# A change to a kernel

A Trainium2 kernel in raw Bass. Each change is traced through the code before it is run; then its result is given, and at the end why.

## The inputs

From the reference program:

~~~python
D_MODEL = 2048
BATCH = 1
SEQ = 256
DEPTH = 1
D_MIX = D_MODEL
SSD_WIDTH = D_MIX // 2
ATT_WIDTH = D_MIX - SSD_WIDTH
SSD_HEAD_DIM = 64
SSD_HEADS = SSD_WIDTH // SSD_HEAD_DIM
SSD_GROUPS = 2
SSD_STATE = 128
SSD_CHUNK = 128
CONV_WIDTH = 4
CONV_CH = SSD_WIDTH + 2 * SSD_GROUPS * SSD_STATE
ATT_HEAD_DIM = 64
ATT_HEADS = ATT_WIDTH // ATT_HEAD_DIM
ATT_KV_HEADS = 4
ATT_GROUP = ATT_HEADS // ATT_KV_HEADS
KV_WIDTH = ATT_KV_HEADS * ATT_HEAD_DIM
CMP_BLOCK = 32
CMP_STRIDE = 16
CMP_HIDDEN = 256
SEL_BLOCK = 64
N_SELECT = 16
WINDOW = 512
Q_BLOCK = 128
N_BRANCH = 3
ROPE_THETA = 500000.0
ROPE_DIM = ATT_HEAD_DIM // 4
D_FF = -((-8 * D_MODEL) // (3 * 256)) * 256
NORM_EPS = 1e-6
NEG_INF = -1e30
FORCE_SCORE = 1e4
IN_WIDTHS = (SSD_WIDTH, CONV_CH, SSD_HEADS, ATT_WIDTH, KV_WIDTH, KV_WIDTH, KV_WIDTH, KV_WIDTH, KV_WIDTH, KV_WIDTH, ATT_HEADS * N_BRANCH)
D_IN = sum(IN_WIDTHS)
A_HEAD_DIM = 128
A_WIDTH = D_MODEL // 2
A_HEADS = A_WIDTH // A_HEAD_DIM
A_CHUNK = 64
def setup_inputs(seed=0):
    out = dict(first_inputs(seed))
    for name, value in second_inputs(seed + 1).items():
        if name != "x":
            out[name + "_2"] = value
    return out
def setup_inputs(seed=0):
    import zlib
    import numpy as np
    out = dict(_drawn_inputs(seed))
    spreads = {}
    factors = {'conv_b': 3.892,
     'cmp_pe_k': 8.0,
     'b_fox_f_2': 6.386,
     'hgrn_norm_w_2': 6.011,
     'norm_mix_post_2': 3.464,
     'norm_ffn_pre_2': 3.327,
     'norm_ffn_post_2': 4.973}
    for name, (base, spread) in spreads.items():
        noise = np.random.default_rng([zlib.crc32(name.encode()), seed]).standard_normal(out[name].shape)
        drawn = base * np.exp(spread * noise) if base else spread * noise
        out[name] = jnp.asarray(drawn.astype(out[name].dtype))
    for name, factor in factors.items():
        out[name] = (out[name] * factor).astype(out[name].dtype)
    return out
~~~

## The kernel

This version passes the check below. Parts that the changes do not touch are left out, as marked.

~~~python
import numpy as np
import concourse.bass as bass
from concourse import mybir
from contextlib import ExitStack
P = 128
D = 2048
T = 256
KT = D // P
CH = 512
FF = 5632
NCH = FF // CH
GROUPS = [(0, 4), (4, 8), (8, 11)]
# ... lines 13 to 16 left out
LEVELS = [64, 32, 16, 8, 4, 2, 1]
# ... lines 18 to 29 left out
class Engine:
    def __init__(self, sem):
        self.sem, self.n, self.queue, self.seen = sem, 0, [], {}
    def do(self, fn, inc=True):
# ... lines 34 to 36 left out
    def wait(self, *marks):
        for m in marks:
            if m is not None and self.seen.get(m[0].name, 0) < m[1]:
                self.seen[m[0].name] = m[1]
                self.queue.append((m, None))
    def last(self):
        return (self.sem, self.n) if self.n else None
    def play(self, eng):
        for fn, inc in self.queue:
            if inc is None:
                eng.wait_ge(fn[0], fn[1])
            else:
                ins = fn(eng)
                if inc:
                    ins.then_inc(self.sem, 1)
def build(nc, ins, out, tap=None):
    F = mybir.dt.float32
# ... lines 54 to 58 left out
    MUL, ADD, SUB, MAX, MIN = ALU.mult, ALU.add, ALU.subtract, ALU.max, ALU.min
    ctx = ExitStack()
    with ctx:
        def sb(name, shape, dt=F):
            return ctx.enter_context(nc.sbuf_tensor(name, shape, dt))
        def sem(name):
            return ctx.enter_context(nc.semaphore(name))
        raw = sb("raw", [P, NRAW, 1024])
        whi = sb("whi", [P, NSPL, 1024], R)
        wlo = sb("wlo", [P, NSPL, 1024], R)
        xhi = sb("xhi", [P, KT, T], R)
        xlo = sb("xlo", [P, KT, T], R)
        h = sb("h", [P, 2, D])
        scr = sb("scr", [P, 2, D])
# ... lines 73 to 78 stand in the diff
        hhi = sb("hhi", [P, KT, T], R)
        hlo = sb("hlo", [P, KT, T], R)
        ps = ctx.enter_context(nc.psum_tensor("ps", [P, 8, 512], F))
        def C(name, rows=P):
            o, w = OFF[name]
            return cst[0:rows, o:o + w]
        V = Engine(sem("s_dve"))
        A = Engine(sem("s_act"))
        E = Engine(sem("s_pe"))
        S = Engine(sem("s_sp"))
# ... lines 89 to 95 left out
        def W_(o, *shape):
            n = int(np.prod(shape))
            ap = W[:, o:o + n]
            if len(shape) == 2:
                return ap.rearrange("p (a b) -> p a b", a=shape[0])
            if len(shape) == 3:
                return ap.rearrange("p (a b c) -> p a b c", a=shape[0], b=shape[1])
            if len(shape) == 4:
                return ap.rearrange("p (a b c d) -> p a b c d", a=shape[0], b=shape[1], c=shape[2])
            return ap
# ... lines 106 to 116 left out
        def act(o, i, f=ACT.Copy, w=(), own=True, **kw):
            A.wait(*w)
            if own:
                A.wait(A.last())
            return A.do(lambda e: e.activation(o, i, f, **kw))
        def tt(o, a, b, op, w=(), own=True):
            V.wait(*w)
            if own:
                V.wait(V.last())
            return V.do(lambda e: e.tensor_tensor(o, a, b, op))
        def ts(o, a, s1, s2, op0, op1=None, w=()):
            V.wait(*w, V.last())
            if op1 is None:
                return V.do(lambda e: e.tensor_scalar(o, a, s1, None, op0))
            return V.do(lambda e: e.tensor_scalar(o, a, s1, s2, op0, op1))
# ... lines 132 to 137 left out
        def vcopy(o, a, w=()):
            V.wait(*w, V.last())
            return V.do(lambda e: e.tensor_copy(o, a))
        def mm(o, l, r, start=True, stop=True, inc=False, w=(), skip=False):
            E.wait(*w)
            return E.do(lambda e: e.matmul(o, l, r, start=start, stop=stop, skip_group_check=skip), inc)
        def tp(o, i, inc=False, w=()):
            E.wait(*w)
            k = i.shape[0]
# ... lines 147 to 168 stand in the diff
            marks = [V.last(), A.last(), E.last()]
            for e in (V, A, E):
                e.wait(*marks)
        items = []
        def item(name, src, kind, ks, ncols, opnd="x", rawonly=False):
            items.append(dict(name=name, src=src, kind=kind, ks=ks, nc=ncols, op=opnd, raw=rawonly))
        def kpairs(a, b):
            return [[k, k + 1] for k in range(a, b, 2)]
        w_in1, w_n1, cmp1, w_outd, gu1, dn1 = (ins[n] for n in ("w_in1", "w_n1", "cmp1", "w_out1", "gu1", "dn1"))
        names = ["k", "q0", "q1", "v", "c", "x0", "x1", "x2", "z0", "z1"]
        kinds = dict(k="feat", q="feat", v="tok", c="feat", x="feat", z="tok")
# ... lines 180 to 186 stand in the diff
        for c in range(4):
            item(f"1oa{c}", w_outd[c][4:8], "tok", kpairs(0, 8), CH, "h")
        for c in range(4):
            item(f"1os{c}", w_outd[c][0:4], "tok", kpairs(8, 16), CH, "h")
        def ffn_items(b, gu, dn):
            for g, (c0, c1) in enumerate(GROUPS):
                for c in range(c0, c1):
                    item(f"{b}fg{c}", gu[0][c], "tok", kpairs(0, KT), CH)
                    item(f"{b}fu{c}", gu[1][c], "tok", kpairs(0, KT), CH)
                for c in range(4):
                    item(f"{b}fd{g}_{c}", dn[c][2 * c0:2 * c1], "tok", kpairs(0, 4 * (c1 - c0)), CH, "h")
        ffn_items(1, gu1, dn1)
        w_in2 = ins["w_in2"]
        names = (["af0", "af1", "aq0", "aq1", "ai0", "ai1", "ag0", "ag1", "bq0", "bq1", "bk0", "bk1", "bv0", "bv1"]
                 + [f"ga{c}" for c in range(4)] + [f"gb{c}" for c in range(4)])
# ... lines 202 to 208 stand in the diff
            item(f"2ub{c}", ins["w_up"][1][c], "tok", kpairs(8, 16), CH)
        for c in range(4):
            item(f"2o{c}", ins["w_o"][c], "tok", kpairs(0, KT), CH, "h")
        ffn_items(2, ins["gu2"], ins["dn2"])
        units = []
        for it in items:
            it["first"] = len(units)
            for u, ks in enumerate(it["ks"]):
                units.append(dict(item=it, u=u, ks=ks, src=it["src"][u], n=len(ks) * it["nc"]))
        state = dict(dma=0, split=0, nraw={})
        def pump_dma(upto=10 ** 9):
            while state["dma"] < min(len(units), upto):
# ... lines 221 to 228 left out
                S.queue.append((lambda e, u=u, slot=slot: e.dma_start(raw[:, slot, 0:u["n"]], u["src"]).then_inc(s_raw[slot], 16), False))
# ... lines 230 to 232 left out
        def pump_split(upto):
            while state["split"] <= min(upto, len(units) - 1):
# ... lines 235 to 245 left out
                lo = tt(wlo[:, s, 0:n], raw[:, r, 0:n], whi[:, s, 0:n].bitcast(F), SUB, w=(hi, split_free[s]), own=False)
# ... lines 247 to 253 left out
        later = []
        def due(n):
            for t in [t for t in later if t[0] <= n]:
                later.remove(t)
                t[1]()
        pe_units = [0]
        pair_at = [0]
        held = []
        def run_item(it, evac, defer=False):
# ... lines 263 to 265 left out
            hi_t, lo_t = opnds[it["op"]]
            nU = len(it["ks"])
            ncol = it["nc"]
            for ui in range(nU):
# ... lines 270 to 272 left out
                pump_dma()
                if ui == 0:
                    E.wait(*pair_free[pair])
                if it["raw"]:
                    E.wait(u["landed"])
# ... lines 278 to 288 stand in the diff
                    E.wait(u["hi"])
                    s = u["slot"]
                    wh = whi[:, s, 0:u["n"]].rearrange("p (k n) -> p k n", n=ncol)
                    wl = wlo[:, s, 0:u["n"]].rearrange("p (k n) -> p k n", n=ncol)
                    nk = len(u["ks"])
                    for kk, k in enumerate(u["ks"]):
# ... lines 295 to 301 stand in the diff
                                xl_ = lo_t[:, k, tb * 128:tb * 128 + 128]
                                mm(o, xl_, wh[:, kk, :], start=f0, stop=False)
                                mm(o, xh_, wh[:, kk, :], start=False, stop=False)
                                last = mm(o, xh_, wl[:, kk, :], start=False, stop=l0, w=(u["lo"],),
                                          inc=(kk == nk - 1 and tb == 1))
                        else:
                            for ct in range(4):
                                o = banks[ct // 2][:, (ct % 2) * 256:(ct % 2) * 256 + 256]
                                wh_ = wh[:, kk, ct * 128:ct * 128 + 128]
                                wl_ = wl[:, kk, ct * 128:ct * 128 + 128]
                                mm(o, wh_, hi_t[:, k, :], start=(f0 and ct % 2 == 0), stop=False, skip=True)
                                mm(o, wh_, lo_t[:, k, :], start=False, stop=False, skip=True)
                                last = mm(o, wl_, hi_t[:, k, :], start=False, stop=l0, skip=True, w=(u["lo"],),
                                          inc=(kk == nk - 1 and ct == 3))
                    split_free[s] = last
                pe_units[0] += 1
                if ui == nU - 1:
                    if defer:
                        def put_off(pair=pair, banks=banks, last=last):
                            pair_free[pair] = list(evac(it, banks, last))
                        held.append(put_off)
# ... lines 323 to 327 left out
        def run(names, evac, side=None, ratio=1, defer=False):
            for nm in names:
                it = items[item_at[0]]
                item_at[0] += 1
                assert it["name"] == nm, (it["name"], nm)
                for _ in run_item(it, evac, defer):
                    for _ in range(ratio):
                        if side is not None:
                            next(side, None)
# ... lines 337 to 347 left out
        def chain(*gens):
            for g in gens:
                yield from g
        junk = W_(WN - 512, 512)
        ones = C("OS")[:, 0:128]
        class Row:
            def __init__(self, width, chunks):
                self.width, self.parts, self.rs, self.m = width, small(2, chunks), small(2), None
            def add(self, tb, c, src, w):
                self.m = act(junk[:, 0:src.shape[1]], src, ACT.Square, accum_out=self.parts[:, tb, c:c + 1], w=w)
            def finish(self):
                p, r = self.parts, self.rs
# ... lines 360 to 362 left out
                else:
                    m = vcopy(r, p[:, :, 0], w=(m,))
                m = ts(r, r, 1.0 / self.width, EPS, MUL, ADD, w=(m,))
                m = act(r, r, ACT.Sqrt, w=(m,))
                self.m = vdo(lambda e: e.reciprocal(r, r), w=(m,))
# ... lines 368 to 382 stand in the diff
            A.wait(*prior)
            V.wait(*prior)
            if wcols is None:
                pv = pb.rearrange("p (a b) -> p a b", a=2)
                hi = act(hi_t[:, k:k + 2, :], pv, w=(m,), own=False)
                lo = tt(lo_t[:, k:k + 2, :], pv, hi_t[:, k:k + 2, :].bitcast(F), SUB, w=(hi,), own=False)
            else:
                for j in range(2):
                    hi = act(hi_t[:, k + j, :], pb[:, j * 256:j * 256 + 256], w=(m,), scale=wcols(k + j), own=False)
                for j in range(2):
                    lo = stt(lo_t[:, k + j, :], pb[:, j * 256:j * 256 + 256], wcols(k + j), hi_t[:, k + j, :].bitcast(F), MUL, SUB, w=(hi,))
            opnd_ready[dst][k] = opnd_ready[dst][k + 1] = (hi, lo)
            return (hi, lo)
        def tiles_T(dst, k, col, marks, wcols=None, prior=(), src=scr):
            b = B.get()
            pb = B.ap(b)
            for j in range(2):
                for tb in range(2):
                    m = tp(pb[:, j * 256 + tb * 128:j * 256 + tb * 128 + 128], src[:, tb, col + j * 128:col + j * 128 + 128],
                           inc=(j == 1 and tb == 1), w=marks)
            ms = evac_split(dst, k, pb, m, wcols, prior)
            B.put(b, *ms)
            return m
# ... lines 406 to 409 left out
        def load_bcw(i, marks):
            def go():
                S.wait(*marks)
                S.queue.append((lambda e: e.dma_start(bcw, ins["wb"][i]).then_inc(s_bc, 16), False))
# ... lines 414 to 417 left out
        def ffn(b, acc_first, row, done, side=None, before=()):
# ... lines 419 to 432 left out
                def transposes():
                    for j in range(0, 4, 2):
                        fst["h_free"] = tiles_T("h", 4 * (c - g0) + j, j * 128, (ms[-1],), prior=(fst.get("down"),), src=Hb)
                later.append((pe_units[0] + 2, transposes))
                return ms
            def ev_down(it, banks, last):
# ... lines 439 to 442 left out
                for tb in range(2):
# ... lines 444 to 446 left out
                    else:
                        ms.append(tt(o, o, banks[tb], ADD, w=(last, A.last() if g == 1 and not acc_first else None)))
# ... lines 449 to 451 left out
            for g, (c0, c1) in enumerate(GROUPS):
                for c in range(c0, c1):
                    run([f"{b}fg{c}"], ev_gate, side)
                    run([f"{b}fu{c}"], ev_up)
                run([f"{b}fd{g}_{c}" for c in range(4)], ev_down)
        qf = W_(0, 8, T)
        qr = W_(2048, 8, T)
        kr = W_(4096, 4, T)
        vt = W_(5120, 2, CH)
        xT = W_(6144, 12, T)
        sz = W_(9216, 2, 1024)
        kraw = W_(11264, 4, T)
        ckv = W_(12288, 4, T)
        flat = W_(13312, 2, 16, 60)
        hid = W_(15232, 2, 2, 60)
        hrep = W_(15472, 2, 240)
        BD = W_(15952, 2, CH)
        SX = W_(16976, 512)
# ... lines 470 to 475 stand in the diff
        flat_ready = []
        gs = small(2, 48)
        dt = small(2, 16)
        aa = small(2, 16)
        zsum = small(24, 4)
# ... lines 481 to 484 left out
        sp = [small(32) for _ in range(4)]
        ec = small(48)
        R1 = {}
        def ev_feat(dst, row, scale=None):
            def ev(it, banks, last):
                n = int(it["name"][-1]) if it["name"][-1].isdigit() else 0
                ms = []
                for b in range(2):
                    o = dst[:, n * 4 + 2 * b:n * 4 + 2 * b + 2, :]
                    pv = banks[b].rearrange("p (a b) -> p a b", a=2)
                    if scale is None:
                        ms.append(tt(o, pv, RB2, MUL, w=(last, R1["RB"])))
                    else:
                        ms.append(stt(o, pv, scale, RB2, MUL, MUL, w=(last, R1["RB"])))
                R1[it["name"]] = ms[-1]
                return ms
# ... lines 501 to 534 left out
        def attend(tasks):
# ... lines 536 to 538 left out
            for i in range(n + 4):
# ... lines 540 to 544 left out
                if 1 <= i < n + 1:
# ... lines 546 to 556 left out
                    A.wait(V.last(), pm_free[i % 2])
# ... lines 558 to 565 left out
                if 3 <= i < n + 3:
# ... lines 567 to 570 left out
                    E.wait(t["pt"])
# ... lines 572 to 586 left out
        def attention1():
            E.wait(R1["rope"], R1["1v"])
# ... lines 589 to 632 left out
        def compressed():
# ... lines 634 to 657 left out
            for tb in range(2):
# ... lines 659 to 688 left out
                for gp in range(2):
                    mt = tp(pb[0:120, gp * 128:gp * 128 + 128], PMs[0][:, gp * 120:gp * 120 + 120], inc=(gp == 1), w=(m,))
# ... lines 691 to 693 left out
                for gp in range(2):
# ... lines 695 to 699 left out
                    B.put(b, m2)
                    tt(att_o(tb, gp), att_o(tb, gp), rt, ADD, w=(m2,))
                yield
        def flatten():
            pes = [C("pek"), C("pev")]
            for kv in range(2):
                for par in range(2):
                    p0 = par * 64
                    for jp in range(2):
                        for q in range(2):
                            for hq in range(2):
                                src = ckv[p0:p0 + 64, kv * 2 + hq, :].rearrange("p (i j) -> p i j", j=16)
                                c0 = (2 * hq + par) * 15
                                o = flat[jp * 64:jp * 64 + 64, kv, 8 * q:8 * q + 8, c0:c0 + 15]
                                i_ = src[:, q:q + 15, jp:16:2].rearrange("p i j -> p j i")
                                pe = pes[kv][p0:p0 + 64, 16 * q + jp:16 * q + 16:2].unsqueeze(2).to_broadcast([64, 8, 15])
                                m = tt(o, i_, pe, ADD, w=(R1["1c"],), own=False)
                    if kv == 1 and par == 1:
                        flat_ready.append(m)
# ... lines 719 to 735 stand in the diff
            e = act(ec[:, 0:16], C("alog"), ACT.Exp)
            m = ts(ec[:, 0:16], ec[:, 0:16], -1.0, None, MUL, w=(e,))
            tt(aa, dt, bc(ec[:, 0:16], 1, [P, 2, 16]), MUL, w=(m,))
            R1["1g"] = V.last()
            R1["1ga"] = A.last()
            return ms
        def ev_conv(it, banks, last):
# ... lines 743 to 745 left out
            for b in range(2):
                ms.append(tt(CT[:, 2 * b:2 * b + 2, :], banks[b].rearrange("p (a b) -> p a b", a=2), RB2, MUL,
                             w=(last, R1["RB"], R1.get("tap0"))))
            first = [None] * 4
            def taps(j):
# ... lines 751 to 754 left out
                if j > 0:
                    t = n * 4 + j - 1
                    o = xT[:, t, :]
                    for q in range(1, 4):
                        m = stt(o[:, q:T], CT[:, j - 1, 0:T - q], cw[:, t * 4 + 3 - q:t * 4 + 4 - q], o[:, q:T], MUL, ADD, w=(first[j - 1],))
                    if j == 4:
                        R1["taps", n] = m
            for j in range(5):
                later.append((pe_units[0] + 1 + j, lambda j=j: taps(j)))
            return ms
        def ev_z(it, banks, last):
            n = int(it["name"][-1])
            ms = [act(sz[:, tb, n * 512:n * 512 + 512], banks[tb], ACT.Silu, w=(last, rowA.m), scale=rowA.rs[:, tb:tb + 1]) for tb in range(2)]
# ... lines 768 to 772 left out
        xe = W_(15360, 1024)
        st = W_(16384, 2, 512)
        cbm = W_(17408, 4, 128)
        UA = W_(17920, 2, 4, 128)
        EE = W_(18944, 2, 4, 128)
# ... lines 778 to 796 stand in the diff
                    b = B.get()
                    pb = B.ap(b)
                    for j in range(4):
                        m = tp(pb[:, j * 128:j * 128 + 128], xT[:, 4 * q + j, tb * 128:tb * 128 + 128], inc=(j == 3), w=(R1["1x2"],))
                    a = act(xs[:, tb, q * 512:q * 512 + 512], pb, w=(m,))
                    B.put(b, a)
                yield
            b = B.get()
            pb = B.ap(b)
            for g in range(2):
                m = tp(pb[:, g * 128:g * 128 + 128], xT[:, 8 + g, 0:128], inc=(g == 1))
            mb = act(Bt, pb[:, 0:256], w=(m,))
            B.put(b, mb)
# ... lines 810 to 812 left out
            b = B.get()
            pb = B.ap(b)
            mm(pb[:, 0:16], C("OS")[:, 128:256], aa[:, 0, :], w=(R1["1g"],))
            m = mm(pb[:, 16:32], C("U"), aa[:, 1, :], inc=True)
            m = act(ec[:, 16:48], pb[:, 0:32], ACT.Exp, w=(m,))
            B.put(b, m)
# ... lines 819 to 824 stand in the diff
                m = mm(pb, Bt[:, g * 128:g * 128 + 128], xe[:, g * 512:g * 512 + 512], inc=True, w=(mxe, mb))
                a = act(st[:, g, :], pb, w=(m,))
                B.put(b, a)
            yield
            for g in range(2):
                b = B.get()
                pb = B.ap(b)
                m = mm(pb, xT[:, 10 + g, 128:256], st[:, g, :], inc=True, w=(a,))
                m = tt(ys[:, 1, g * 512:g * 512 + 512].rearrange("p (h d) -> p h d", h=8), pb.rearrange("p (h d) -> p h d", h=8),
                       bc(ec[:, 32 + 8 * g:40 + 8 * g], 2, [P, 8, 64]), MUL, w=(m,))
                B.put(b, m)
            b = B.get()
            pb = B.ap(b)
            for c in range(2):
                for g in range(2):
                    m = mm(pb[:, (2 * c + g) * 128:(2 * c + g) * 128 + 128], xT[:, 8 + g, c * 128:c * 128 + 128],
                           xT[:, 10 + g, c * 128:c * 128 + 128], inc=(c == 1 and g == 1))
            mcb = tt(cbm, pb.rearrange("p (a b) -> p a b", a=4), bc(C("U"), 1, [P, 4, 128]), MUL, w=(m,))
            B.put(b, mcb)
# ... lines 844 to 851 left out
            mu, seg, me, mk, va, obs = {}, {}, {}, {}, {}, {}
            for i in range(-1, n + 4):
# ... lines 854 to 858 left out
                if i >= 3 and i - 3 < n and part[i - 3][2] == 1:
                    g, c, _ = part[i - 3]
# ... lines 861 to 871 left out
                if 0 <= i - 1 < n:
                    g, c, _ = part[i - 1]
                    mk[i - 1] = tt(MM[:, (i - 1) % 2, :, :], EE[:, (i - 1) % 2, :, :], bc(cbm[:, 2 * c + g, :], 1, [P, 4, 128]), MUL,
                                   w=(me[i - 1], va.get(i - 3), mcb))
                if i + 1 < n:
                    g, c, hq = part[i + 1]
                    h0 = 8 * g + 4 * hq
# ... lines 879 to 894 left out
        aq = W_(S0, 8, T)
# ... lines 896 to 900 left out
        DD = W_(S0 + 9728, 4, T)
        QE = W_(S0 + 10752, 4, T)
# ... lines 903 to 906 left out
        def lower_bounds():
            l0, l1 = C("lb0"), C("lb1")
# ... lines 909 to 917 left out
            A.wait(m)
        def ev_af(it, banks, last):
# ... lines 920 to 927 left out
            for t in range(n * 4, n * 4 + 4):
                ts(ak[:, t, :], ak[:, t, :], lbt[:, 1, t:t + 1], None, MUL, w=(mk,))
                act(ab[:, t, :], ab[:, t, :], ACT.Ln, scale=lbt[:, 1, t:t + 1], bias=lbt[:, 0, t:t + 1], w=(mk,))
                V.wait(A.last())
# ... lines 932 to 935 left out
        def ev_t1024(dst, func=ACT.Copy):
            def ev(it, banks, last):
                n = int(it["name"][-1])
                ms = [act(dst[:, tb, n * 512:n * 512 + 512], banks[tb], func, w=(last, R1["rsB"]), scale=rsB[:, tb:tb + 1]) for tb in range(2)]
                R1[it["name"]] = ms[-1]
                return ms
            return ev
        def ev_ga(which):
            def ev(it, banks, last):
                n = int(it["name"][-1])
                ms = []
                for tb in range(2):
                    o = W[:, which * 4096 + n * 1024 + tb * 512:which * 4096 + n * 1024 + tb * 512 + 512]
                    ms.append(act(o, banks[tb], ACT.Sigmoid, w=(last, R1["rsB"], R1["fox"] if which else None), scale=rsB[:, tb:tb + 1]))
                R1[it["name"]] = ms[-1]
                return ms
            return ev
        rsB = small(2)
        gsil = scr[:, :, 1024:2048]
        def hgrn():
            E.wait(R1["2ai1"])
            for hg in range(2):
                h0 = 4 * hg
                vdo(lambda e: e.memset(AM, 0.0), w=(E.last(),))
                if hg == 0:
                    vdo(lambda e: e.memset(QE, 0.0))
                    vdo(lambda e: e.memset(KE, 0.0))
                seq = [0, 128] + LEVELS
                mE = None
                def decay(m_):
                    nb = T // (2 * m_)
                    bv = ab[:, h0:h0 + 4, :].rearrange("p h (n s m) -> p (h n) s m", s=2, m=m_)
                    dv = DD.rearrange("p h (n s m) -> p (h n) s m", s=2, m=m_)
                    anc = bv[:, :, 0, m_ - 1].unsqueeze(2).to_broadcast([P, 4 * nb, m_])
# ... lines 970 to 979 stand in the diff
                    ql, kl = (QE, KE) if m_ else (aq[:, h0:h0 + 4, :], ak[:, h0:h0 + 4, :])
                    if m_ == 128:
                        bs = [B.get()]
                        pb = B.ap(bs[0])
                        for r in range(4):
                            m = mm(pb[:, r * 128:r * 128 + 128], kl[:, r, 0:128], ql[:, r, 128:256], inc=(r == 3), w=(me,))
                    else:
                        bs = [B.get(), B.get()]
                        for c in range(2):
                            pb = B.ap(bs[c])
                            for r in range(4):
                                m = mm(pb[:, r * 128:r * 128 + 128], kl[:, r, c * 128:c * 128 + 128], ql[:, r, c * 128:c * 128 + 128],
                                       inc=(r == 3 and c == 1), w=(me,))
                    if li + 1 < len(seq):
# ... lines 994 to 1000 stand in the diff
                        lix = 0 if m_ == 0 else 1 + LEVELS.index(m_)
                        mask = C("lev")[:, lix * 128:lix * 128 + 128].bitcast(I32)
                        for c in range(2):
                            pb = B.ap(bs[c])
                            B.put(bs[c], vdo(lambda e, c=c, pb=pb, mask=mask: e.copy_predicated(
# ... lines 1006 to 1009 left out
                for c in range(2):
                    b = B.get()
                    bs.append(b)
                    pb = B.ap(b)
                    for r in range(4):
                        hd = h0 + r
                        o = pb[:, r * 128:r * 128 + 128]
                        m = mm(o, AM[:, 4 * c + r, :], ai[:, c, hd * 128:hd * 128 + 128], start=True, stop=(c == 0), w=(ma,),
                               inc=(r == 3 and c == 0))
                        if c == 1:
                            m = mm(o, A2[:, r, :], ai[:, 0, hd * 128:hd * 128 + 128], start=False, stop=True, inc=(r == 3))
                yield
                for c in range(2):
# ... lines 1023 to 1031 left out
                    o = scr[:, c, h0 * 128:h0 * 128 + 512].rearrange("p (h d) -> p h d", h=4)
                    B.put(bs[c], tt(o, pv, bc(t4, 2, [P, 4, 128]), MUL))
# ... lines 1034 to 1044 left out
        def ev_bf(it, banks, last):
            ms = []
            for tb in range(2):
                ms.append(stt(lf[:, tb, :], banks[tb][:, 0:8], rsB[:, tb:tb + 1], C("bfox"), MUL, ADD, w=(last, R1["rsB"])))
            l16 = lf.rearrange("p a b -> p (a b)")
            softplus(l16, l16, 16, w=(ms[-1],), neg=True)
            R1["2bf"] = V.last()
            return ms
# ... lines 1053 to 1058 stand in the diff
            V.wait(A.last())
            tasks = []
            def task(tb, h0, nh, first, lastt):
                Kn, nb = 128 * (tb + 1), tb + 1
                L0 = LU[:, 0, 0:nh, :]
                L1 = LU[:, 1, 0:nh, :]
                def scores(pb):
                    lu = tt(L0, bc(C("U"), 1, [P, nh, 128]), bc(lf[:, tb, h0:h0 + nh], 2, [P, nh, 128]), MUL, w=(E.last(), R1["2bf"]))
                    if tb:
                        lu = tt(L1, bc(ones, 1, [P, nh, 128]), bc(lf[:, 0, h0:h0 + nh], 2, [P, nh, 128]), MUL)
                    for r in range(nh):
                        o = pb[:, r * Kn:r * Kn + Kn]
                        mm(o, bq[:, h0 + r, tb * 128:tb * 128 + 128], bk[:, h0 + r, 0:Kn], start=True, stop=False)
                        if tb:
                            mm(o[:, 0:128], LU[:, 1, r, :], C("OS")[:, 128:256], start=False, stop=False, w=(lu,))
                        m = mm(o, LU[:, 0, r, :], C("OS")[:, 256 - Kn:256], start=False, stop=True, inc=(r == nh - 1), w=(lu,))
                    return m
                def values(po, pt):
                    for r in range(nh):
                        for kb in range(nb):
                            c = ((h0 + r) % 4) * 128
# ... lines 1080 to 1084 left out
                if lastt:
                    n0, hq = len(tasks) + 1 - 4 // nh, h0 // 4
                    def fin(po, pv):
                        w4 = wgt[:, 0:4].rearrange("p (a b) -> p a b", b=nh)
# ... lines 1089 to 1117 left out
            def transposes():
                for j in range(0, 4, 2):
                    tiles_T("h", 4 * n + j, n * 512 + j * 128, (R1[f"mg{n}"],), prior=(R1[f"mg{n}"],))
            later.append((pe_units[0] + 2, transposes))
            return ms
        def ev_acc(dst, add, row=None):
            def ev(it, banks, last):
                n = int(it["name"][-1])
                ms = []
                for tb in range(2):
                    o = dst[:, tb, n * 512:n * 512 + 512]
                    ms.append(tt(o, o, banks[tb], ADD, w=(last,)) if add else act(o, banks[tb], w=(last,)))
                    if row is not None:
                        row.add(tb, n, o, (ms[-1],))
                R1["acc"] = ms[-1]
                if add:
                    V.wait(ms[-1])
                return ms
# ... lines 1136 to 1144 left out
        def chunk_T(n, m, row, wname, src=h, delay=1, prior=None):
            def go():
                for tb in range(2):
                    row.add(tb, n, src[:, tb, n * 512:n * 512 + 512], (m,))
                for j in range(0, 4, 2):
                    tiles_T("x", 4 * n + j, n * 512 + j * 128, (m,), wcols=lambda k: C(wname)[:, k:k + 1] if isinstance(wname, str) else wname[:, k:k + 1],
                            prior=(prior or m,), src=src)
                if n == 3:
                    row.finish()
# ... lines 1154 to 1157 left out
        rowA, rowS, rowF, rowX, rowY, rowP, rowZ = Row(D, 4), Row(1024, 2), Row(D, 4), Row(D, 4), Row(D, 4), Row(D, 4), Row(D, 4)
# ... lines 1159 to 1163 left out
        def load(sem_, o, i):
            n_c[0] += 1
            S.queue.append((lambda e: e.dma_start(o, i).then_inc(sem_, 16), False))
# ... lines 1167 to 1175 left out
        for tb in range(2):
            load(s_x, h[:, tb, :], ins["x"][tb])
        load(s_k, cst[:, NPAR:], ins["cst"][:, NPAR:])
        A.wait((s_c, 16))
        V.wait((s_c, 16))
        def x_tiles(q):
            for k in range(4 * q, 4 * q + 4):
                w = C("anw")[:, k:k + 1]
                hi = act(xhi[:, k, :], xt[:, k, :], w=((s_xt[q], 16),), scale=w, own=False)
                lo = stt(xlo[:, k, :], xt[:, k, :], w, xhi[:, k, :].bitcast(F), MUL, SUB, w=(hi, (s_xt[q], 16)))
                opnd_ready["x"][k] = (hi, lo)
        def start_side():
# ... lines 1188 to 1192 left out
            x_tiles(3)
            for _ in range(6):
                yield
            for tb in range(2):
                for c in range(4):
# ... lines 1198 to 1208 stand in the diff
        next(side)
        run(["1k"], ev_feat(kraw, None), side, defer=True)
        run(["1q0"], ev_feat(qf, None), side)
        for _ in side:
            pass
# ... lines 1214 to 1220 stand in the diff
        run(["1x0"], ev_conv, side)
        run(["1mk", "1mv"], ev_cmp, att)
        def second():
            yield from att
            yield from compressed()
            yield from attention_T()
            yield from ssd()
# ... lines 1228 to 1238 stand in the diff
        def done1(c, m):
            chunk_T(c, m, rowX, fwn)
        A.wait(tt(fwn, C("fnl"), C("nmp"), MUL))
        ffn(1, True, rowF, done1, before=before)
        lower_bounds()
        def x2():
            yield
            V.wait(mb)
            for tb in range(2):
                for c in range(4):
                    o = h[:, tb, c * 512:c * 512 + 512]
                    m = stt(o, o, rowX.rs[:, tb:tb + 1], bcw[:, c * 512:c * 512 + 512], MUL, MUL, w=(rowX.m, E.last()))
                    rowZ.add(tb, c, o, (m,))
                    if c % 2:
                        yield
            m = rowZ.finish()
# ... lines 1255 to 1262 stand in the diff
        keep = nc.dram_tensor("keep", (P, 2 * D), F, kind="Internal").ap()
        ones256 = C("OS")[:, 0:1].to_broadcast([P, T])
        side = x2()
        run(["2af0"], ev_af, side, defer=True)
        run(["2af1"], ev_af, side)
        for _ in side:
            pass
        run(["2aq0", "2aq1"], ev_feat(aq, None))
        run(["2ai0", "2ai1"], ev_t1024(ai))
        V.wait((s_keep, 16))
        side = hgrn()
        run(["2ag0", "2ag1"], ev_t1024(gsil, ACT.Silu), side)
# ... lines 1275 to 1286 stand in the diff
            tiles_T("x", k, k * 128, (R1["oa"],), wcols=lambda kk: C("hnw"), prior=(xdone,))
        for k in range(8, 16, 2):
            R1["o_T"] = tiles_T("x", k, k * 128, (R1["fox"],), prior=(xdone,))
        S.wait(R1["o_T"])
        S.queue.append((lambda e: e.dma_start(h[:, :, :].rearrange("p a b -> p (a b)"), keep).then_inc(s_keep, 16), False))
        mb = load_bcw(1, [V.last(), A.last(), E.last()])
        run([f"2ua{c}" for c in range(4)], ev_ua)
        run([f"2ub{c}" for c in range(4)], ev_ub)
        before = (V.last(), A.last(), E.last())
        def ev_o(it, banks, last):
            c = int(it["name"][-1])
            ms = []
            for tb in range(2):
                rowY.add(tb, c, banks[tb], (last,))
                ms.append(tt(scr[:, tb, c * 512:c * 512 + 512], banks[tb], bcw[:, c * 512:c * 512 + 512], MUL, w=(rowY.m, mb)))
            return ms
        run([f"2o{c}" for c in range(4)], ev_o)
# ... lines 1304 to 1309 left out
        prior = E.last()
# ... lines 1311 to 1322 left out
        side = posts()
        next(side)
        ffn(2, False, rowP, done2, side=side, before=before)
        flush()
        rowG.finish()
        for c in range(4):
            for tb in range(2):
                S.wait(post(c, rowG, tb))
                S.queue.append((lambda e, tb=tb, c=c: e.dma_start(out[tb][:, c * 512:c * 512 + 512], h[:, tb, c * 512:c * 512 + 512]).then_inc(s_out, 16), False))
        S.wait((s_out, 16 * 8))
        assert item_at[0] == len(items) and state["dma"] == len(units)
        with nc.Block() as block:
            @block.sync
            def _(e):
                S.play(e)
            @block.scalar
            def _(e):
                A.play(e)
            @block.vector
            def _(e):
                V.play(e)
            @block.tensor
            def _(e):
                E.play(e)
def constants():
# ... lines 1348 to 1350 left out
    def put(name, a):
        o, w = OFF[name]
        c[:a.shape[0], o - NPAR:o - NPAR + w] = a.reshape(a.shape[0], -1)
# ... lines 1354 to 1399 left out
def kernel(**inputs):
# ... lines 1401 to 1404 left out
    z, xbc, dtr, q, kc, vc, ks, vs, kw, vw, gate = np.split(w, np.cumsum([1024, 1536, 16, 1024] + [256] * 6), axis=1)
# ... lines 1406 to 1409 left out
    aq, af, ai, ag, bq, bk, bv, bf, ga, gb = np.split(w2, np.cumsum([1024] * 7 + [8, 2048]), axis=1)
# ... lines 1411 to 1416 left out
        cols.append(np.concatenate([pe, pe], axis=0))
# ... lines 1418 to 1444 left out
    ins = {k[3:]: nc.dram_tensor(k, v.shape, mybir.dt.float32, kind="ExternalInput").ap() for k, v in arrays.items()}
# ... lines 1446 to 1449 left out
~~~

## The check

Each version is built for the chip and then run in the instruction-level simulator with its race detector on. The run must end, and the outputs must be finite and agree with the reference within bounds. A version can fail by a data race, a semaphore race, a deadlock, NaN or inf, wrong values, a read of memory that it has not written, or a refusal by the build. The simulator fills memory that was never written with NaN and refuses most reads of bytes that still belong to an earlier tile.

## Change 1, to the kernel above

~~~diff
--- before.py
+++ after.py
@@ -73,6 +73,7 @@
         cst = sb("cst", [P, NCST])
         sm = sb("sm", [P, 1280])
         RB = sb("RB", [P, T])
+        thin = sb("thin", [64, T])
         WN = (nc.sbuf_bytes_remaining // 4 - 64) // 2 * 2
         with nc.sbuf_tensor("W", [P, WN], F) as Wt:
             W = Wt
@@ -147,22 +148,15 @@
             return E.do(lambda e: e.transpose(o, i, C("ident")[0:k, 0:k]), inc)
         class Banks:
             def __init__(self):
-                self.free, self.busy, self.at = [[] for _ in range(4)], [False] * 4, 0
+                self.free, self.idle = [[] for _ in range(4)], [0, 1, 2, 3]
             def get(self):
-                for _ in range(4):
-                    i = self.at
-                    self.at = (self.at + 1) % 4
-                    if not self.busy[i]:
-                        break
-                else:
-                    raise AssertionError("no bank")
-                self.busy[i] = True
+                i = self.idle.pop(0)
                 E.wait(*self.free[i])
                 return i
             def ap(self, i):
                 return ps[:, 4 + i, :]
             def put(self, i, *marks):
-                self.busy[i] = False
+                self.idle.append(i)
                 self.free[i] = list(marks)
         B = Banks()
         def fence():
@@ -180,7 +174,7 @@
         for n, nm in enumerate(names):
             item("1" + nm, w_in1[n], kinds[nm[0]], kpairs(0, KT), CH)
             if nm == "v":
-                item("1g", w_n1, "tok", [list(range(KT))], 64)
+                item("1g", w_n1, "thin", [list(range(KT))], 64)
             if nm == "x0":
                 item("1mk", cmp1[0], "cmp", [list(range(4 * u, 4 * u + 4)) for u in range(4)], 256, rawonly=True)
                 item("1mv", cmp1[1], "cmp", [list(range(4 * u, 4 * u + 4)) for u in range(4)], 256, rawonly=True)
@@ -202,7 +196,7 @@
         for n, nm in enumerate(names):
             item("2" + nm, w_in2[n], "feat" if nm[:2] in ("af", "aq", "bq", "bk") else "tok", kpairs(0, KT), CH)
             if nm == "bv1":
-                item("2bf", ins["w_n2"], "tok", [list(range(KT))], 8)
+                item("2bf", ins["w_n2"], "thin", [list(range(KT))], 8)
         for c in range(4):
             item(f"2ua{c}", ins["w_up"][0][c], "tok", kpairs(0, 8), CH)
         for c in range(4):
@@ -278,11 +272,8 @@
                     w4 = raw[:, gi % NRAW, 0:u["n"]].rearrange("p (k n) -> p k n", n=ncol)
                     kv = 0 if it["name"] == "1mk" else 1
                     for kk, k in enumerate(u["ks"]):
-                        for ht in range(2):
-                            last = mm(banks[0][:, ht * 60:ht * 60 + 60], w4[:, kk, ht * 128:ht * 128 + 128],
-                                      flat[:, kv, k, :], start=(k == 0 and ht == 0), stop=(k == 15),
-                                      inc=(kk == len(u["ks"]) - 1 and ht == 1), skip=True,
-                                      w=flat_ready if kk == 0 else ())
+                        last = mm(banks[0][0:60, 0:256], flat[:, kv, k, :], w4[:, kk, :], start=(k == 0), stop=(k == 15),
+                                  inc=(kk == len(u["ks"]) - 1), w=flat_ready if kk == 0 else ())
                     u["freed"] = (last,)
                     pump_dma()
                 else:
@@ -295,7 +286,12 @@
                         E.wait(*(opnd_ready[it["op"]][k] or ()))
                         f0 = ui == 0 and kk == 0
                         l0 = ui == nU - 1 and kk == nk - 1
-                        if it["kind"] == "tok":
+                        if it["kind"] == "thin":
+                            o = banks[0][0:ncol, 0:T]
+                            mm(o, wh[:, kk, :], hi_t[:, k, :], start=f0, stop=False)
+                            mm(o, wh[:, kk, :], lo_t[:, k, :], start=False, stop=False)
+                            last = mm(o, wl[:, kk, :], hi_t[:, k, :], start=False, stop=l0, inc=(kk == nk - 1), w=(u["lo"],))
+                        elif it["kind"] == "tok":
                             for tb in range(2):
                                 o = banks[tb][:, 0:ncol]
                                 xh_ = hi_t[:, k, tb * 128:tb * 128 + 128]
@@ -368,15 +364,16 @@
                 return self.m
         RB2 = RB[:, :].unsqueeze(1).to_broadcast([P, 2, T])
         def spread(rs, w):
+            for tb in range(2):
+                m = ts(rsq[:, tb, :], ones, rs[:, tb:tb + 1], None, MUL, w=w)
+            yield
             b = B.get()
             pb = B.ap(b)
             for tb in range(2):
-                m = ts(rsq[:, tb, :], ones, rs[:, tb:tb + 1], None, MUL, w=w)
-            for tb in range(2):
                 m = mm(pb[:, tb * 128:tb * 128 + 128], rsq[:, tb, :], C("ident"), inc=(tb == 1), w=(m,))
-            m = vcopy(RB[:, :], pb[:, 0:256], w=(m,))
-            B.put(b, m)
-            return m
+            R1["RB"] = vcopy(RB[:, :], pb[:, 0:256], w=(m,))
+            B.put(b, R1["RB"])
+            held.pop()()
         rsq = small(2, 128)
         def evac_split(dst, k, pb, m, wcols, prior):
             hi_t, lo_t = opnds[dst]
@@ -470,6 +467,7 @@
         PMs = [W_(17488, 512), W_(18000, 512)]
         PTs = [W_(18512, 512), W_(19024, 512)]
         RT = W_(20048, 512)
+        hidT = W_(19536, 2, 256)
         CT = W_(20560, 4, T)
         kcT = W_(21584, 60)
         assert 21644 <= WN - 512, WN
@@ -719,17 +717,38 @@
                     yield
         def ev_cmp(it, banks, last):
             kv = 0 if it["name"] == "1mk" else 1
-            m = act(hid[:, kv, :, :], banks[0][:, 0:120].rearrange("p (a b) -> p a b", a=2), ACT.Silu, w=(last,))
-            R1[it["name"]] = m
+            m = act(hidT[0:60, kv, :], banks[0][0:60, 0:256], ACT.Silu, w=(last,))
+            def transposes():
+                b = B.get()
+                pb = B.ap(b)
+                for ht in range(2):
+                    mt = tp(pb[:, ht * 60:ht * 60 + 60], hidT[0:60, kv, ht * 128:ht * 128 + 128], inc=(ht == 1), w=(m,))
+                R1[it["name"]] = a = act(hid[:, kv, :, :], pb[:, 0:120].rearrange("p (a b) -> p a b", a=2), w=(mt,))
+                B.put(b, a)
+            later.append((pe_units[0] + 2, transposes))
             return [m]
         def ev_v(it, banks, last):
             ms = [act(vt[:, tb, :], banks[tb], w=(last, rowA.m), scale=rowA.rs[:, tb:tb + 1]) for tb in range(2)]
             R1[it["name"]] = ms[-1]
             return ms
+        def ev_thin(then):
+            def ev(it, banks, last):
+                n = it["nc"]
+                m = act(thin[0:n, :], banks[0][0:n, 0:T], w=(last,))
+                def go():
+                    b = B.get()
+                    pb = B.ap(b)
+                    for tb in range(2):
+                        mt = tp(pb[:, tb * 64:tb * 64 + n], thin[0:n, tb * 128:tb * 128 + 128], inc=(tb == 1), w=(m,))
+                    B.put(b, *then(it, [pb[:, 0:64], pb[:, 64:128]], mt))
+                later.append((pe_units[0] + 2, go))
+                return [m]
+            return ev
         def ev_g1(it, banks, last):
             ms = []
             for tb in range(2):
                 m = act(gs[:, tb, :], banks[tb][:, 16:64], ACT.Sigmoid, w=(last, rowA.m), scale=rowA.rs[:, tb:tb + 1])
+            for tb in range(2):
                 ms.append(stt(dt[:, tb, :], banks[tb][:, 0:16], rowA.rs[:, tb:tb + 1], C("dtb"), MUL, ADD, w=(m,)))
             d32 = dt.rearrange("p a b -> p (a b)")
             m = softplus(d32, d32, 32, w=(V.last(),))
@@ -778,19 +797,20 @@
         MM = W_(19968, 2, 4, 128)
         Bt = W_(20992, 256)
         def attention_T():
-            yield
-            marks = (V.last(),)
+            R1["attended"] = marks = (V.last(), A.last(), E.last())
+            yield
             for k in range(0, 8, 2):
-                tiles_T("h", k, 1024 + k * 128, marks, prior=marks + (E.last(), A.last()))
+                tiles_T("h", k, 1024 + k * 128, marks, prior=marks)
                 yield
         def ssd():
             while ("taps", 2) not in R1:
                 yield
-            V.wait(E.last(), A.last())
-            A.wait(E.last(), V.last())
+            V.wait(*R1["attended"])
+            A.wait(*R1["attended"])
             for t in range(0, 12, 4):
                 m = act(xT[:, t:t + 4, :], xT[:, t:t + 4, :], ACT.Silu, w=(R1["taps", 2],), own=False)
             R1["1x2"] = m
+            yield
             yield
             for tb in range(2):
                 for q in range(2):
@@ -819,6 +839,7 @@
             yield
             mxe = tt(xe.rearrange("p (h d) -> p h d", h=16), xd[:, 0, :].rearrange("p (h d) -> p h d", h=16),
                      bc(ec[:, 16:32], 2, [P, 16, 64]), MUL, w=(m, mx))
+            yield
             for g in range(2):
                 b = B.get()
                 pb = B.ap(b)
@@ -970,10 +991,10 @@
                     tt(dv[:, :, 1, :], bv[:, :, 1, :], anc, SUB, w=(R1["2af1"], R1["2aq1"]))
                     md = tt(dv[:, :, 0, :], anc, bv[:, :, 0, :], SUB, own=False)
                     return act(DD, DD, ACT.Exp, w=(md,))
-                def factors(m_):
+                def factors(m_, mp):
                     def v(ap):
                         return ap.rearrange("p h (n s m) -> p (h n) s m", s=2, m=m_)
-                    tt(v(QE)[:, :, 1, :], v(aq[:, h0:h0 + 4, :])[:, :, 1, :], v(DD)[:, :, 1, :], MUL, w=(mE, E.last()))
+                    tt(v(QE)[:, :, 1, :], v(aq[:, h0:h0 + 4, :])[:, :, 1, :], v(DD)[:, :, 1, :], MUL, w=(mE, mp))
                     return tt(v(KE)[:, :, 0, :], v(ak[:, h0:h0 + 4, :])[:, :, 0, :], v(DD)[:, :, 0, :], MUL, own=False)
                 me = R1["2aq1"]
                 for li, m_ in enumerate(seq):
@@ -994,7 +1015,7 @@
                         mE = decay(seq[li + 1])
                     yield
                     if li + 1 < len(seq):
-                        me = factors(seq[li + 1])
+                        me = factors(seq[li + 1], m)
                     if m_ == 128:
                         B.put(bs[0], vcopy(A2, B.ap(bs[0]).rearrange("p (a b) -> p a b", a=4), w=(m,)))
                     else:
@@ -1053,6 +1074,8 @@
         foxw = [W_(S0 + 9216 + 512 * i, 512) for i in range(5)]
         def fox():
             nonlocal SXt, PMs, PTs
+            while "2bf" not in R1:
+                yield
             SXt, PMs, PTs = foxw[0], foxw[1:3], foxw[3:5]
             E.wait(R1["2bv1"], R1["2bk1"])
             A.wait(R1["oa"])
@@ -1198,11 +1221,11 @@
                     rowA.add(tb, c, h[:, tb, c * 512:c * 512 + 512], ((s_x, 32),))
                 yield
             rowA.finish()
+            yield
             E.wait((s_k, 16))
             V.wait((s_k, 16))
             A.wait((s_k, 16))
-            R1["RB"] = spread(rowA.rs, (rowA.m,))
-            held.pop()()
+            yield from spread(rowA.rs, (rowA.m,))
             yield
         x_tiles(0)
         side = start_side()
@@ -1214,7 +1237,7 @@
         assert not held
         run(["1q1"], ev_feat(qf, None), rope(kraw, kr, 4, (R1["1k"],)))
         run(["1v"], ev_v, rope(qf, qr, 8, (R1["1q1"],)))
-        run(["1g"], ev_g1)
+        run(["1g"], ev_thin(ev_g1))
         att = attention1()
         run(["1c"], ev_feat(ckv, None), att)
         side = both(att, flatten())
@@ -1228,11 +1251,12 @@
         side = second()
         run(["1x1", "1x2"], ev_conv, side)
         run(["1z0", "1z1"], ev_z, side)
+        n = 0
         while opnd_ready["h"][7] is None:
-            next(side)
+            next(side); n += 1
+        print("left", n)
         run([f"1oa{c}" for c in range(4)], ev_acc(h, True), side)
-        for _ in side:
-            pass
+        print("left", sum(1 for _ in side))
         before = (V.last(), A.last(), E.last())
         run([f"1os{c}" for c in range(4)], ev_os)
         mb = load_bcw(0, before)
@@ -1255,8 +1279,7 @@
             R1["rsB"] = tt(rsB, rowZ.rs, rowX.rs, MUL)
             while not held:
                 yield
-            R1["RB"] = spread(rsB, (R1["rsB"],))
-            held.pop()()
+            yield from spread(rsB, (R1["rsB"],))
             yield
             S.wait(m)
             S.queue.append((lambda e: e.dma_start(keep, h[:, :, :].rearrange("p a b -> p (a b)")).then_inc(s_keep, 16), False))
@@ -1275,12 +1298,11 @@
         run(["2bq0", "2bq1"], ev_feat(bq, None, 128.0 ** -0.5), side)
         run(["2bk0", "2bk1"], ev_feat(bk, None), side)
         run(["2bv0", "2bv1"], ev_t1024(bv_), side)
-        run(["2bf"], ev_bf, side)
+        run(["2bf"], ev_thin(ev_bf), side)
         side = chain(side, fox())
         run([f"2ga{c}" for c in range(4)], ev_ga(0), side)
         run([f"2gb{c}" for c in range(4)], ev_ga(1), side)
-        for _ in side:
-            pass
+        print("left", sum(1 for _ in side))
         xdone = E.last()
         m = V.last()
         for k in range(0, 8, 2):
~~~

### Trace

1. The hunks, in order.
- New SBUF tensor `thin` [64, T]; `WN` shrinks.
- `Banks`: `get` pops the oldest idle bank of PSUM banks 4 to 7.
- Items `1g` and `2bf` become kind `thin`.
- `cmp` matmul: operands swapped, output `banks[0][0:60, 0:256]`.
- `thin` matmul branch: output `banks[0][0:ncol, 0:T]`.
- `spread` becomes a generator and runs `held.pop()()`.
- `hidT = W_(19536, 2, 256)`.
- `ev_cmp`: Silu into `hidT`; transposes and the `hid` write go to `later`.
- `ev_thin`: copy to `thin`, deferred transposes, then `ev_g1` or `ev_bf`.
- `ev_g1`: one loop becomes two.
- `attention_T`, `ssd`: waits use `R1["attended"]`; extra yields.
- `factors` waits on `mp` in place of `E.last()`.
- `fox` spins until `"2bf"` is in `R1`.
- Call sites and prints.

2. Space. `thin` costs 256 × 4 = 1024 bytes a partition, so `WN` drops by 256 words; the total cannot be formed. `hidT` covers words 19536 to 20048, between `PTs[1]` (ends 19536) and `RT` (starts 20048). The printed `ssd` tiles `EE` (18944 to 19968) and `MM` (19968 to 20992) overlap it. Their writers follow `V.wait(*R1["attended"])` and `A.wait(*R1["attended"])`, whose TensorE mark is taken after `compressed`, later than the `hidT` transposes.

3. `Banks`. `get` still waits on `free[i]` and `put` still records the marks. The choice of bank changes, and each bank keeps its own marks. The attention pipeline holds at most what it held before; the new deferred users take one bank and return it inside one call. How many banks `attend` holds across a yield is in left-out lines.

4. `cmp` matmul. `flat[:, kv, k, :]` is [128, 60] stationary and `w4[:, kk, :]` is [128, 256] moving, giving [60, 256], half a bank. Trips: k = 0 has `start`, k = 7 accumulates, k = 15 has `stop`. One group now owns the bank, so dropping `skip` is sound. The last matmul of each unit increments, and `u["freed"]` takes that mark. Each `tp` input is [60, 128], identity [60, 60], output [128, 60] at columns 0 and 60; `act` reads `pb[:, 0:120]`, all written.

5. Is `R1["1mv"]` set before `compressed` needs it? It is now written two units after the evacuation. `second()` first drains `att` at one step a unit, so `compressed` starts after the remainder of `att`. The length of `att` and the reads inside `compressed` are left out.

6. `thin` matmul. `wh[:, kk, :]` is [128, 64] (or [128, 8]) stationary, `hi_t[:, k, :]` is [128, 256] moving. The three products are wh·hi, wh·lo, wl·hi, the same terms as the `tok` branch. k = 0 starts, k = 15 stops and increments, and `split_free[s] = last` follows. `ev` copies `banks[0][0:n, 0:T]` into `thin[0:n, :]` after `last`; `go` transposes after `m`. For n = 64 the outputs are `pb[:, 0:64]` and `pb[:, 64:128]`; for n = 8, columns 0:8 and 64:72, which is what `banks[tb][:, 0:8]` reads. The second write of `thin` waits on a TensorE mark far later than the first transposes.

7. Bank sharing in `ev_g1`. Both token blocks now lie in one bank. The Trainium skill, "PSUM — Partial Sum Buffer", states that two engines on one bank and quadrant collide, reads against reads and disjoint columns included. Does VectorE read while ScalarE still reads? The loop split leaves `m` as the tb = 1 Sigmoid, and `act` has `own=True`, so that Sigmoid waited for the tb = 0 one. Both `stt` carry `w=(m,)`. `B.put(b, *ms)` records the two `stt` marks, which lie after both ScalarE reads. In `ev_bf` only VectorE reads the bank, after `last` = `mt`.

8. Deferred `ev_g1`. `gs`, `dt`, `aa`, `R1["1g"]` and `R1["1ga"]` now appear two units into `1c`, while `att = attention1()` is already being stepped once a unit. Would a reader come first? A lookup `R1["1ga"]` before then stops the build; the lines of `attention1` and `attend` that read `gs` are left out. The printed first line, `E.wait(R1["rope"], R1["1v"])`, uses neither key. `ssd` reads `R1["1g"]` many items later.

9. `spread`. The `ts` into `rsq` are traced, then a yield, then the bank is taken, so no bank is held over the yield. `mm` waits on the tb = 1 `ts`, which waited on `V.last()`. `R1["RB"]` is set before `held.pop()()`, whose `ev_feat` reads it. In `start_side`, two added yields postpone the pop; `for _ in side: pass` drains it before `assert not held`. In `x2`, eight yields of the row loop plus the first put the pop around the first units of `2af1`; the yield inside `spread` moves it one unit, within that item's eight, before its evacuation or at the drain only if later. Counting: `2af0` makes about 8 steps, the loop needs 1 + 4 yields (two per tb), so the earlier count of eight is wrong; `x2` sits at `while not held` until `2af0` ends, and the pop falls on the second step after. That precedes the `2af1` evacuation.

10. `ssd` waits. The old waits took the current `E.last()`, `A.last()`, `V.last()`. The new marks are taken when `compressed` ends, before the four `tiles_T("h", ...)` calls. Do the dropped waits cover a live hazard? Those transposes read `scr[:, tb, 1024:2048]` and write `hhi`/`hlo`. `ssd` writes `xT`, and `xs`, `ys`, `xd`, whose definitions are left out. The first `xs` write waits on `m`, a transpose issued after those of `tiles_T`. The in-place Silu on `xT` waits on `R1["taps", 2]`, a VectorE mark later than all taps. `evac_split` gets `prior` with all three engines, so earlier readers of `hhi` are covered. `R1["attended"]` exists, since `attention_T` runs before `ssd`.

11. The yield after `mxe` only delays the matmul, which keeps `w=(mxe, mb)`.

12. `factors`. The hazard is overwriting `QE`, `KE` while level li's matmuls read them. `mp` is `m`, the last matmul of that level, carrying `inc`. The Trainium skill, "TensorE: Matmul & The Clock Gate", states that matmuls complete in program order, so that mark covers the level. The `KE` write has `own=False` but follows the waits queued on VectorE for the `QE` write.

13. `fox`. `R1["2bf"]` is set by `go` during `2ga0`; the spin yields until then, and `scores` waits on it for `lf`. The final drain finishes `fox`.

14. Weighing. No printed line gives a certain fault. Open points sit in left-out lines: key lookups in steps 5 and 8, the `WN` margin, bank occupancy. The riskiest new access is the shared-bank read in `ev_g1`, closed by `w=(m,)` after the loop split. The forecast is a pass, with a race or a build stop in unseen lines as the remaining risk.

Verdict before the run: it passes the check (chance of passing: 66 in 100).

### Result

The version passed the check.

## Why change 1 passed

A near version failed with a data race:

~~~text
PsumBankConflict: PSUM bank conflict (core 0): DVE READ(ps) and the earlier Activation READ(ps) both use PSUM bank 4, partitions 0-31, and nothing orders them: the earlier instruction is Activation instruction #68 and engine DVE is only synchronized with Activation instructions through #67.
Prior Instruction I-2901 : ACT Activation wait:S[s_act]>=67 out=[dt.float32@sm_set+304:[[1280, 128], [1, 48]]] in=[dt.float32@ps_set+2128:[[4096, 128], [1, 48]], 0, dt.float32@sm_set+883:[[1280, 128], [1, 1]], 0] func=ActivationFunctionType.Sigmoid  update:S[s_act]++1
[cut]
~~~

From that version to this one:

~~~diff
--- before.py
+++ after.py
@@ -749,4 +749,5 @@
             for tb in range(2):
                 m = act(gs[:, tb, :], banks[tb][:, 16:64], ACT.Sigmoid, w=(last, rowA.m), scale=rowA.rs[:, tb:tb + 1])
+            for tb in range(2):
                 ms.append(stt(dt[:, tb, :], banks[tb][:, 0:16], rowA.rs[:, tb:tb + 1], C("dtb"), MUL, ADD, w=(m,)))
             d32 = dt.rearrange("p a b -> p (a b)")
~~~

The weakest place is the deferred `ev_g1`. `ev_thin` passes it `[pb[:, 0:64], pb[:, 64:128]]`, so both token blocks now lie in one PSUM bank; in the old `tok` form each block had its own bank. The deciding rule comes from the Trainium skill, "PSUM — Partial Sum Buffer": ScalarE and VectorE on one bank and quadrant at once collide, reads against reads and disjoint columns included.

The added second `for tb in range(2):` keeps this right. After the first loop, `m` is the tb = 1 Sigmoid, which waited on `A.last()` and so followed the tb = 0 Sigmoid. Both `stt` carry `w=(m,)`, so VectorE reads the bank only after both ScalarE reads, and `B.put` records the `stt` marks.

The near version has one loop, so the tb = 0 `stt` waits only on the tb = 0 Sigmoid. The message matches: I-2901 is a Sigmoid over 48 columns, and its input offset 2128 = 4 × 512 + 64 + 16 is `banks[1][:, 16:64]` in bank 4. It is Activation #68, while DVE is synchronized only through #67. The DVE instruction is cut from the message; of the two VectorE reads of that bank in `ev_g1`, only the tb = 0 `stt` waits on #67 and not on #68. By the skill page such a collision raises an error and corrupts reads on a chip; a chip run is not run.

The trace in hindsight. Step 7 decided it. Step 9 opened with "eight yields of the row loop", then corrected itself to four (two per tb) plus the first. Its "the pop falls on the second step after" holds when the step entering `spread` is counted as the first; which unit that step falls in rests on left-out lines of `run_item`. Steps 3, 5, 8 and 10 rested on left-out lines. The result settles, for the simulator, the `R1` key lookups, the `WN` margin, bank occupancy and the narrowed `ssd` waits.

To carry over. When a change packs outputs that had separate PSUM banks into one bank, list every ScalarE and VectorE access to that bank and check that each waits on the other engine's last earlier access, even for reads of disjoint columns.
